# HGRN2 values projected straight into token layout, with w_in chunks reordered and the head-group schedule moved

A Trainium2 kernel in Tile, reviewed for correctness before it was run.

## The reference

~~~python
import jax, jax.numpy as jnp
from jax import lax
import numpy as np
D_MODEL = 2048
BATCH = 1
SEQ = 256
DEPTH = 1
HG_HEADS = 8
HG_KDIM = 128
HG_VDIM = 128
HG_QF = HG_HEADS * HG_KDIM
HG_WIDTH = HG_HEADS * HG_VDIM
HG_CHUNK = 64
AT_HEADS = 16
AT_KV_HEADS = 2
AT_HEAD_DIM = 64
AT_GROUP = AT_HEADS // AT_KV_HEADS
AT_WIDTH = AT_HEADS * AT_HEAD_DIM
AT_KV_WIDTH = AT_KV_HEADS * AT_HEAD_DIM
WINDOW = 128
BLOCK = 128
D_FF = 4 * D_MODEL
EPS = 1e-6
SPLIT_SIZES = (HG_QF, HG_QF, HG_WIDTH, HG_WIDTH, AT_WIDTH, AT_KV_WIDTH, AT_KV_WIDTH, D_MODEL, D_MODEL)
D_IN = sum(SPLIT_SIZES)
kernel_name = "hybrid_hgrn2_swa_sink_gated"
def rmsnorm(x, g):
    xf = x.astype(jnp.float32)
    y = xf * lax.rsqrt(jnp.mean(xf * xf, axis=-1, keepdims=True) + EPS)
    return (y * g.astype(jnp.float32)).astype(x.dtype)
def alibi_slopes(n):
    return jnp.asarray(2.0 ** (-8.0 * (np.arange(n, dtype=np.float32) + 1.0) / n), dtype=jnp.float32)
def hgrn2(q, f_logit, i, lb):
    bsz, t_len, _ = q.shape
    n_chunks = t_len // HG_CHUNK
    c = HG_CHUNK
    lb = lb.astype(jnp.float32)
    qf = jax.nn.silu(q.astype(jnp.float32))
    fg = lb + (1.0 - lb) * jax.nn.sigmoid(f_logit.astype(jnp.float32))
    kf = 1.0 - fg
    logf = jnp.log(fg)
    def chunks(a, d):
        return a.reshape(bsz, n_chunks, c, HG_HEADS, d).transpose(0, 1, 3, 2, 4)
    q_c = chunks(qf, HG_KDIM)
    k_c = chunks(kf, HG_KDIM)
    g_c = chunks(logf, HG_KDIM)
    v_c = chunks(i.astype(jnp.float32), HG_VDIM)
    cum = jnp.cumsum(g_c, axis=3)
    ref = cum[:, :, :, c // 2 - 1:c // 2]
    a = jnp.einsum('bnhck,bnhsk->bnhcs', q_c * jnp.exp(cum - ref), k_c * jnp.exp(ref - cum))
    causal = jnp.tril(jnp.ones((c, c), dtype=bool))
    a = jnp.where(causal, a, 0.0)
    o_intra = jnp.einsum('bnhcs,bnhsv->bnhcv', a, v_c)
    last = cum[:, :, :, -1:]
    q_out = q_c * jnp.exp(cum)
    k_state = k_c * jnp.exp(last - cum)
    decay_last = jnp.exp(last[:, :, :, 0, :])
    def step(state, xs):
        qo, ks, vs, dl = xs
        o = jnp.einsum('bhck,bhkv->bhcv', qo, state)
        state = dl[..., None] * state + jnp.einsum('bhck,bhcv->bhkv', ks, vs)
        return state, o
    xs = (jnp.moveaxis(q_out, 1, 0), jnp.moveaxis(k_state, 1, 0),
          jnp.moveaxis(v_c, 1, 0), jnp.moveaxis(decay_last, 1, 0))
    s0 = jnp.zeros((bsz, HG_HEADS, HG_KDIM, HG_VDIM), jnp.float32)
    _, o_inter = lax.scan(step, s0, xs)
    o = o_intra + jnp.moveaxis(o_inter, 0, 1)
    return o.transpose(0, 1, 3, 2, 4).reshape(bsz, t_len, HG_HEADS, HG_VDIM)
def swa_sinks(q, k, v, sinks):
    bsz, t_len = q.shape[0], q.shape[1]
    nb = t_len // BLOCK
    qb = q.reshape(bsz, nb, BLOCK, AT_KV_HEADS, AT_GROUP, AT_HEAD_DIM)
    pad = jnp.zeros((bsz, BLOCK, AT_KV_HEADS, AT_HEAD_DIM), k.dtype)
    def band(a):
        ap = jnp.concatenate([pad, a], axis=1).reshape(bsz, nb + 1, BLOCK, AT_KV_HEADS, AT_HEAD_DIM)
        return jnp.concatenate([ap[:, :-1], ap[:, 1:]], axis=2)
    kb = band(k)
    vb = band(v)
    scale = AT_HEAD_DIM ** -0.5
    s = jnp.einsum('bnqhgd,bnkhd->bnhgqk', qb, kb).astype(jnp.float32) * scale
    qi = jnp.arange(BLOCK)[:, None]
    kj = jnp.arange(2 * BLOCK)[None, :]
    dist = qi + BLOCK - kj
    in_band = (dist >= 0) & (dist < WINDOW)
    blk = jnp.arange(nb)[:, None, None]
    valid = in_band[None] & ((blk > 0) | (kj[None] >= BLOCK))
    slopes = alibi_slopes(AT_HEADS)
    bias = -slopes[:, None, None] * dist.astype(jnp.float32)[None]
    s = s + bias.reshape(AT_KV_HEADS, AT_GROUP, BLOCK, 2 * BLOCK)[None, None]
    s = jnp.where(valid[None, :, None, None], s, -jnp.inf)
    sink = sinks.astype(jnp.float32).reshape(AT_KV_HEADS, AT_GROUP)[None, None, :, :, None, None]
    m = jnp.maximum(jnp.max(s, axis=-1, keepdims=True), sink)
    p = jnp.exp(s - m)
    p = p / (jnp.sum(p, axis=-1, keepdims=True) + jnp.exp(sink - m))
    o = jnp.einsum('bnhgqk,bnkhd->bnqhgd', p.astype(v.dtype), vb)
    return o.reshape(bsz, t_len, AT_WIDTH)
def setup_inputs(seed: int = 0) -> dict:
    key = jax.random.key(seed)
    ks = jax.random.split(key, 14)
    f32 = jnp.float32
    L = DEPTH
    return {
        "x": jax.random.normal(ks[0], (BATCH, SEQ, D_MODEL), f32),
        "norm_mix": 1.0 + 0.1 * jax.random.normal(ks[1], (L, D_MODEL), f32),
        "w_in": jax.random.normal(ks[2], (L, D_MODEL, D_IN), f32) * D_MODEL ** -0.5,
        "lb_logits": 0.5 * jax.random.normal(ks[3], (L, HG_QF), f32),
        "hg_norm": 1.0 + 0.1 * jax.random.normal(ks[4], (L, HG_VDIM), f32),
        "q_norm": 1.0 + 0.1 * jax.random.normal(ks[5], (L, AT_HEAD_DIM), f32),
        "k_norm": 1.0 + 0.1 * jax.random.normal(ks[6], (L, AT_HEAD_DIM), f32),
        "sinks": 0.5 * jax.random.normal(ks[7], (L, AT_HEADS), f32),
        "w_hg_out": jax.random.normal(ks[8], (L, HG_WIDTH, D_MODEL), f32) * HG_WIDTH ** -0.5,
        "w_at_out": jax.random.normal(ks[9], (L, AT_WIDTH, D_MODEL), f32) * AT_WIDTH ** -0.5,
        "w_out": jax.random.normal(ks[10], (L, D_MODEL, D_MODEL), f32) * D_MODEL ** -0.5,
        "norm_ffn": 1.0 + 0.1 * jax.random.normal(ks[11], (L, D_MODEL), f32),
        "w_up": jax.random.normal(ks[12], (L, D_MODEL, D_FF), f32) * D_MODEL ** -0.5,
        "w_down": jax.random.normal(ks[13], (L, D_FF, D_MODEL), f32) * (0.5 * D_FF ** -0.5),
    }
def reference(x, norm_mix, w_in, lb_logits, hg_norm, q_norm, k_norm, sinks,
              w_hg_out, w_at_out, w_out, norm_ffn, w_up, w_down):
    bsz, t_len, _ = x.shape
    lbp = jax.nn.softmax(lb_logits.astype(jnp.float32), axis=0)
    lower_bounds = jnp.cumsum(lbp, axis=0) - lbp[0:1]
    offsets = [int(v) for v in np.cumsum(SPLIT_SIZES)[:-1]]
    for l in range(DEPTH):
        h = rmsnorm(x, norm_mix[l])
        z = h @ w_in[l]
        hq, hf, hi, hgate, aq, ak, av, g_hg, g_at = jnp.split(z, offsets, axis=-1)
        o_hg = hgrn2(hq, hf, hi, lower_bounds[l]).astype(x.dtype)
        o_hg = rmsnorm(o_hg, hg_norm[l]) * jax.nn.silu(hgate.reshape(bsz, t_len, HG_HEADS, HG_VDIM))
        y_hg = o_hg.reshape(bsz, t_len, HG_WIDTH) @ w_hg_out[l]
        qa = rmsnorm(aq.reshape(bsz, t_len, AT_HEADS, AT_HEAD_DIM), q_norm[l])
        ka = rmsnorm(ak.reshape(bsz, t_len, AT_KV_HEADS, AT_HEAD_DIM), k_norm[l])
        va = av.reshape(bsz, t_len, AT_KV_HEADS, AT_HEAD_DIM)
        y_at = swa_sinks(qa, ka, va, sinks[l]) @ w_at_out[l]
        mixed = jax.nn.sigmoid(g_hg) * y_hg + jax.nn.sigmoid(g_at) * y_at
        x = x + mixed @ w_out[l]
        h2 = rmsnorm(x, norm_ffn[l])
        x = x + jnp.square(jax.nn.relu(h2 @ w_up[l])) @ w_down[l]
    return x
_drawn_inputs = setup_inputs
def setup_inputs(seed=0):
    import zlib
    import numpy as np
    out = dict(_drawn_inputs(seed))
    spreads = {}
    factors = {'q_norm': 3.847, 'k_norm': 3.766, 'sinks': 36.931}
    for name, (base, spread) in spreads.items():
        noise = np.random.default_rng([zlib.crc32(name.encode()), seed]).standard_normal(out[name].shape)
        drawn = base * np.exp(spread * noise) if base else spread * noise
        out[name] = __import__('jax').numpy.asarray(drawn.astype(out[name].dtype))
    for name, factor in factors.items():
        out[name] = (out[name] * factor).astype(out[name].dtype)
    return out
~~~

## The kernel before

This version passed the check below.

Parts that the change does not touch are left out, as marked.

~~~python
import math
from contextlib import ExitStack
import numpy as np
import concourse.bass as bass
import concourse.tile as tile
from concourse import mybir
from concourse._compat import with_exitstack
F32 = mybir.dt.float32
F32R = mybir.dt.float32r
I32 = mybir.dt.int32
AF = mybir.ActivationFunctionType
ALU = mybir.AluOpType
AX = mybir.AxisListType
PSUM = bass.MemoryType.PSUM
P = 128
T = 256
D = 2048
KT = D // P
EPS = 1e-6
HG_HEADS = 8
AT_HEADS = 16
CHUNK = 64
D_FF = 8192
LN2 = math.log(2.0)
N_IN = 74
N_UP = D_FF // P
N_DOWN = D_FF // P
C_ID, C_DIST, C_MASK = 0, 128, 512
R_ONES, R_BLK = 0, 128
C_W = 640
R_W = 256
P_NM, P_NF, P_LB, P_HGN, P_QN, P_KN, P_SINK = 0, 16, 32, 40, 41, 42, 43
P_W = 59
# ... lines 34 to 48 left out
):
    nc = tc.nc
    ctx.enter_context(tc.manual_schedule())
    big = ctx.enter_context(tc.tile_pool(name="big", bufs=1))
    big.tile([P, 224], F32, name="pad0")
    raws = ctx.enter_context(tc.tile_pool(name="raws", bufs=4))
    split = ctx.enter_context(tc.tile_pool(name="split", bufs=3))
    ev = ctx.enter_context(tc.tile_pool(name="ev", bufs=2))
    base = ctx.enter_context(tc.tile_pool(name="base", bufs=1))
    psm = ctx.enter_context(tc.tile_pool(name="psm", bufs=4, space=PSUM))
    pss = ctx.enter_context(tc.tile_pool(name="pss", bufs=4, space=PSUM))
# ... lines 60 to 68 left out
    S_MIX = N_IN
    S_OUT = S_MIX + KT
    S_FF = S_OUT + KT
    S_END = len(chunks)
    AHEAD = 3
    N_START = 4
    T_START = 12
    START_LEAD = 4
    dg = base.tile([P, 2, 2, P], F32R, name="dg")
    cr = base.tile([P, R_W], F32R, name="cr")
    rstd = base.tile([P, T], F32, name="rstd")
    consts = base.tile([P, C_W], F32, name="consts")
    params = base.tile([P, 64], F32, name="params")[:, 0:P_W]
    lb = base.tile([P, HG_HEADS], F32, name="lb")
    omlb = base.tile([P, HG_HEADS], F32, name="omlb")
    kn8 = base.tile([P, 8], F32, name="kn8")[:, 0:1]
    r1 = base.tile([P, 8], F32, name="r1")[:, 0:2]
    sm = base.tile([P, 4, 2], F32, name="sm")
    base.tile([P, 24], F32, name="pad")
# ... lines 88 to 96 left out
    def load(i):
        if i < S_END:
            raw_of[i] = raws.tile([P, KT, P], F32, tag="raw", name=f"raw{i}")
            nc.sync.dma_start(raw_of[i], chunks[i])
    def split_hi(h):
        i, q = divmod(h, 2)
        if N_START <= i < S_END:
            hi = hi_of[h] = split.tile([P, 8, P], F32R, tag="hi", bufs=4, name=f"hi{h}")
            nc.scalar.copy(hi, raw_of[i][:, 8 * q : 8 * q + 8, :])
    def split_lo(h):
        i, q = divmod(h, 2)
        if N_START <= i < S_END:
            lo = lo_of[h] = split.tile([P, 8, P], F32R, tag="lo", bufs=3, name=f"lo{h}")
            nc.vector.tensor_sub(lo, raw_of[i][:, 8 * q : 8 * q + 8, :], hi_of[h].bitcast(F32))
    def split_act(dst, src, copy=nc.scalar.copy):
        copy(dst[..., 0, :], src)
        nc.vector.tensor_sub(dst[..., 1, :], src, dst[..., 0, :].bitcast(F32))
# ... lines 114 to 140 left out
    def psum_main(i):
        return psm.tile([P, 2 * T], F32, tag="mm", name=f"mm{i}")
    def psum_side(n):
        return pss.tile([P, 512], F32, tag="sd", name=n)
    def total(ps, n):
        t = ev.tile([P, T], F32, tag="t", name=f"t{n}")
        s = ev.tile([P, T], F32, tag="s", bufs=3, name=f"s{n}")
# ... lines 148 to 164 left out
    def open_pool(name, bufs):
        st = ExitStack()
        pools[name] = (st, st.enter_context(tc.tile_pool(name=name, bufs=bufs)))
# ... lines 168 to 170 left out
    pe_side, post = {}, {}
    def at_pe(s, f):
        pe_side.setdefault(s, []).append(f)
    def at_post(s, f):
        post.setdefault(s, []).append(f)
    acts = {}
    def new_act(key, tag):
        acts[key] = big.tile([P, KT, 2, T], F32R, tag=tag, name=key)
        return acts[key]
    hT = new_act("hT", "A")
    xs = big.tile([P, KT, 2, T], F32, tag="C", name="xs")
# ... lines 182 to 186 left out
    aqz = ap_pool.tile([P, 8, T], F32, name="aqz")
    akz = ap_pool.tile([P, T], F32, name="akz")
    avz = ap_pool.tile([P, T], F32, name="avz")
    avt = ap_pool.tile([P, 2, P], F32, name="avt")
    start = open_pool("start", 6)
    cr0 = aqz[:, 0, :]
    raw0 = [start.tile([P, KT, P], F32, bufs=1, name=f"raw{i}") for i in range(N_START)]
# ... lines 194 to 213 left out
    def x_part(lo, hi):
        for k in range(lo, hi):
            g = params[:, P_NM + k : P_NM + k + 1]
            nc.scalar.activation(hT[:, k, 0, :], xv[:, k, :], AF.Copy, scale=g)
            nc.vector.scalar_tensor_tensor(
                hT[:, k, 1, :], xv[:, k, :], g, hT[:, k, 0, :].bitcast(F32), ALU.mult, ALU.subtract
            )
    units = [(i, q) for q in range(4) for i in range(N_START)]
    start_w = {}
    def start_split(n):
        if n >= len(units):
            return
        i, q = units[n]
        if i == 0 and q > 0:
            x_part(4 * q, 4 * q + 4)
        src = raw0[i][:, 4 * q : 4 * q + 4, :]
        hi = start.tile([P, 4, P], F32R, tag="shi", name=f"shi{n}")
        lo = start.tile([P, 4, P], F32R, tag="slo", name=f"slo{n}")
        nc.scalar.copy(hi, src)
        nc.vector.tensor_sub(lo, src, hi.bitcast(F32))
        start_w[n] = hi, lo
# ... lines 235 to 239 left out
    def constants():
        nc.vector.tensor_copy(cr, cr0)
        nc.vector.tensor_scalar(kn8, kng, 0.125, None, ALU.mult)
    def lower_bounds():
        logit = params[:, P_LB : P_LB + HG_HEADS]
# ... lines 245 to 251 left out
    def sums(ps, lhsT, hi, lo):
        nc.tensor.matmul(ps, lhsT=lhsT, rhs=hi, start=True, stop=False)
        nc.tensor.matmul(ps, lhsT=lhsT, rhs=lo, start=False, stop=True)
    def norm_tok(total_sq, r):
        v, q = sm[:, 1, :], sm[:, 2, :]
# ... lines 257 to 263 left out
        for t in range(2):
            nc.scalar.activation(dg[:, 0, t, :], ident, AF.Copy, scale=r[:, t : t + 1])
            nc.vector.scalar_tensor_tensor(
                dg[:, 1, t, :], ident, r[:, t : t + 1], dg[:, 0, t, :].bitcast(F32), ALU.mult, ALU.subtract
            )
    norm_ps = {}
    def norm_pe(name):
        ps = norm_ps[name] = psum_side(f"rstd{name}")
        sums(ps[:, 0:T], ones, *(dg[:, a].rearrange("p t c -> p (t c)") for a in range(2)))
    def norm_post(name):
        nc.scalar.copy(rstd, norm_ps[name][:, 0:T])
    def squares(t):
        part = xtok[:, 8 * t : 8 * t + 8, :]
        nc.scalar.activation(part, part, AF.Square, accum_out=sm[:, 0, t : t + 1])
    at_post(7, lambda: squares(0))
    at_post(8, lambda: squares(1))
    at_post(8, lower_bounds)
    at_post(9, constants)
    at_post(9, lambda: norm_tok(sm[:, 0, :], r1))
    at_pe(10, lambda: norm_pe("1"))
    at_post(11, lambda: norm_post("1"))
    evac = {}
    def evac_z(ps, n, dst):
        s = total(ps, n)
        nc.gpsimd.tensor_mul(dst, s, rstd)
    hg = {}
    def to_hgrn():
        close_pool("start")
        hg["pool"] = hp = open_pool("hg", 1)
        hg["aT"] = [hp.tile([P, 4, P], F32, name=f"aT{i}") for i in range(2)]
        for t in hg["aT"]:
            nc.gpsimd.memset(t, 0.0)
    def group(g):
        b = 8 * g
        H = (2 * g, 2 * g + 1)
        st = {}
        def g2(n):
            return hg["pool"].tile([P, 2, T], F32, tag="g2", bufs=9, name=f"{n}_{g}")
        def g2r(n):
            return hg["pool"].tile([P, 4, P], F32R, tag="g2", bufs=9, name=f"{n}_{g}")
        def zt():
            if "z" not in st:
                st["z"] = hg["pool"].tile([P, 6, T], F32, tag="z", bufs=2, name=f"z_{g}")
            return st["z"]
        def vt():
            if "vT" not in st:
                st["vT"] = hg["pool"].tile([P, 2, T], F32, tag="vT", name=f"vT_{g}")
            return st["vT"]
        for j in range(6):
            evac[b + j] = [(1, 0, lambda ps, n, j=j: evac_z(ps, n, zt()[:, j, :]))]
        for j in range(2):
            evac[b + 6 + j] = [(1, 0, lambda ps, n, j=j: evac_z(ps, n, vt()[:, j, :]))]
        def post_sig():
            z = zt()
            sg = st["sg"] = hg["pool"].tile([P, 4, T], F32, tag="sg", name=f"sg_{g}")
            nc.scalar.activation(z[:, 0:2, :], z[:, 0:2, :], AF.Sigmoid)
            nc.scalar.activation(sg, z[:, 2:6, :], AF.Sigmoid)
        def post_fg():
            z = zt()
            for i, h in enumerate(H):
                nc.vector.tensor_scalar(
                    z[:, i, :], z[:, i, :], omlb[:, h : h + 1], lb[:, h : h + 1], ALU.mult, ALU.add
                )
            small = st["small"] = hg["pool"].tile([P, 2, T], I32, tag="g2", bufs=9, name=f"small_{g}")
            nc.vector.tensor_scalar(small, z[:, 0:2, :], 2.0**-60, None, ALU.is_lt)
        def post_ln():
            fg = zt()[:, 0:2, :]
            lf, lfb = g2("lf"), g2("lfb")
            nc.scalar.activation(lfb, fg, AF.Ln, scale=2.0**62)
            nc.scalar.activation(lf, fg, AF.Ln)
            nc.scalar.preload_act_table_set("natural_log_exp_and_others")
            st.update(lf=lf, lfb=lfb)
        def post_guard():
            z = zt()
            nc.gpsimd.tensor_scalar(st["lfb"], st["lfb"], -62.0 * LN2, None, ALU.add)
            kf = st["kf"] = g2("kf")
            nc.gpsimd.tensor_scalar(kf, z[:, 0:2, :], -1.0, 1.0, ALU.mult, ALU.add)
            nc.gpsimd.tensor_mul(z[:, 2:6, :], z[:, 2:6, :], st["sg"])
        def scan_view():
            return st["lf"].rearrange("p i (c a r) -> p (i c) a r", c=4, a=8)
        def post_pick():
            nc.vector.copy_predicated(st["lf"], st["small"], st["lfb"])
# ... lines 346 to 356 left out
        def chunked(t):
            return t.rearrange("p i (c r) -> p (i c) r", c=4)
        def post_diff():
            c = chunked(st["lf"])
            d1, d2 = st["d1"], st["d2"] = g2("d1"), g2("d2")
            nc.vector.tensor_sub(chunked(d1), c, c[:, :, 31:32].broadcast_to([P, 8, CHUNK]))
            nc.gpsimd.tensor_sub(chunked(d2), c[:, :, 63:64].broadcast_to([P, 8, CHUNK]), c)
        def post_exp1():
            en = st["en"] = g2("en")
            nc.scalar.activation(en, st["d1"], AF.Exp, scale=-1.0)
            nc.scalar.activation(st["d1"], st["d1"], AF.Exp)
        def post_exp2():
            nc.scalar.activation(st["lf"], st["lf"], AF.Exp)
            nc.scalar.activation(st["d2"], st["d2"], AF.Exp)
        def pe9():
            ps = psum_side(f"vtr_{g}")
            for t in range(2):
                for i in range(2):
                    nc.tensor.transpose(
                        ps[:, (2 * t + i) * P : (2 * t + i + 1) * P], st["vT"][:, i, t * P : (t + 1) * P], ident
                    )
            st["ps9"] = ps
        def post9():
            z, kf = zt(), st["kf"]
            q4 = z[:, 2:4, :].rearrange("p i (c r) -> p i c r", c=4)
            k4, grow, rest = (t.rearrange("p i (c r) -> p i c r", c=4) for t in (kf, st["lf"], st["d2"]))
            qq, kk, cross, carry, vtok = (g2(n) for n in ("qq", "kk", "cross", "carry", "vtok"))
            x4 = cross.rearrange("p a (i t c) -> p a i t c", i=2, t=2)
            y4 = carry.rearrange("p a (i t c) -> p a i t c", i=2, t=2)
            nc.vector.tensor_mul(qq, z[:, 2:4, :], st["d1"])
            nc.vector.tensor_mul(kk, kf, st["en"])
            nc.gpsimd.tensor_mul(x4[:, 1], k4[:, :, 0::2, :], rest[:, :, 0::2, :])
            nc.gpsimd.tensor_mul(y4[:, 0, :, 1, :], k4[:, :, 1, :], rest[:, :, 1, :])
            nc.vector.tensor_mul(x4[:, 0], q4[:, :, 1::2, :], grow[:, :, 1::2, :])
            nc.gpsimd.tensor_mul(y4[:, 1, :, 0, :], q4[:, :, 2, :], grow[:, :, 2, :])
            wide = [P, 2, CHUNK]
            nc.gpsimd.tensor_mul(y4[:, 0, :, 0, :], x4[:, 1, :, 0, :], grow[:, :, 1, 63:64].broadcast_to(wide))
            nc.gpsimd.tensor_mul(y4[:, 1, :, 1, :], x4[:, 0, :, 1, :], grow[:, :, 2, 63:64].broadcast_to(wide))
            nc.scalar.copy(vtok.rearrange("p i t -> p (i t)"), st["ps9"])
            st.update(
                qq=qq,
                kk=kk,
                x4=x4,
                y4=carry.rearrange("p a (i c) -> p a i c", i=2),
                vtok=vtok.rearrange("p i (t c) -> p (i t) c", t=2),
            )
        def pe10():
            psk = psum_side(f"kst_{g}")
            psa = psum_side(f"a_{g}")
            x4, y4 = st["x4"], st["y4"]
            for t in range(2):
                for i in range(2):
                    o = (2 * t + i) * P
                    for r in range(2):
                        tok = slice(t * P + r * CHUNK, t * P + (r + 1) * CHUNK)
                        nc.tensor.matmul(
                            psa[r * CHUNK : (r + 1) * CHUNK, o + r * CHUNK : o + (r + 1) * CHUNK],
                            lhsT=st["kk"][:, i, tok],
                            rhs=st["qq"][:, i, tok],
                            start=True,
                            stop=True,
                        )
                    nc.tensor.matmul(
                        psa[0:CHUNK, o + CHUNK : o + P], lhsT=x4[:, 1, i, t, :], rhs=x4[:, 0, i, t, :], start=True, stop=True
                    )
            for i in range(2):
                nc.tensor.transpose(psk[:, i * P : (i + 1) * P], y4[:, 0, i, :], ident)
            st.update(psk=psk, psa=psa)
        def post10():
            aT = hg["aT"][g % 2]
            kst = st["kst"] = hg["pool"].tile([P, 2, P], F32, tag="kst", name=f"kst_{g}")
            nc.scalar.copy(kst, st["psk"][:, 0:T].rearrange("p (n c) -> p n c", n=2))
            psa = st["psa"].rearrange("p (n c) -> p n c", n=4)
            for r in range(2):
                rows, cols = slice(r * CHUNK, (r + 1) * CHUNK), slice(r * CHUNK, P)
                nc.vector.copy_predicated(
                    aT[rows, :, cols],
                    mask[rows, cols].unsqueeze(1).broadcast_to([CHUNK, 4, P - r * CHUNK]),
                    psa[rows, :, cols],
                )
            st["aT"] = aT
        def pe11():
            ps = st["psS"] = psum_side(f"kv_{g}")
            for i in range(2):
                nc.tensor.matmul(
                    ps[:, i * P : (i + 1) * P], lhsT=st["kst"][:, i, :], rhs=st["vtok"][:, i, :], start=True, stop=True
                )
        def post11():
            S = st["S"] = hg["pool"].tile([P, 2, P], F32, tag="S", name=f"S_{g}")
            nc.scalar.copy(S, st["psS"][:, 0:T].rearrange("p (n c) -> p n c", n=2))
        def pe12():
            ps = psum_side(f"o_{g}")
            for i in range(2):
                for t in range(2):
                    o = i * T + t * P
                    nc.tensor.matmul(
                        ps[:, o : o + P],
                        lhsT=st["vtok"][:, 2 * t + i, :],
                        rhs=st["aT"][:, 2 * t + i, :],
                        start=True,
                        stop=t == 0,
                    )
                nc.tensor.matmul(ps[:, o : o + P], lhsT=st["S"][:, i, :], rhs=st["y4"][:, 1, i, :], start=False, stop=True)
            st["pso"] = ps
        def post12():
            o = st["o"] = hg["pool"].tile([P, 2, T], F32, tag="o", name=f"o_{g}")
            sq = st["sq"] = g2("osq")
            hi = st["sqh"] = g2r("osqh")
            ps = st["pso"].rearrange("p (i t) -> p i t", i=2)
            nc.scalar.activation(hi.rearrange("p n c -> p (n c)"), st["pso"], AF.Square)
# ... lines 467 to 477 left out
        def pe13():
            ps = psum_side(f"oms_{g}")
            sums(ps, ones, *(st[n].rearrange("p n c -> p (n c)") for n in ("sqh", "sql")))
            st["psn"] = ps
        def post13():
            st["v"] = mean_eps(st["psn"].rearrange("p (i t) -> p i t", i=2), P, g2("ov"))
        def post13b():
            st["r"] = rsqrt_start(st["v"], g2, f"o{g}")
        def post14():
            o = st["o"]
            r = rsqrt_finish(*st["r"])
            nc.vector.scalar_tensor_tensor(o, o, hgn, r, ALU.mult, ALU.mult)
        def post15():
            split_act(acts["oact"][:, 2 * g : 2 * g + 2], st["o"])
        for kind, off, f in (
            (at_post, 13, post_sig),
            (at_post, 14, post_fg),
            (at_post, 15, post_ln),
            (at_post, 16, post_guard),
            (at_post, 17, post_pick),
            (at_post, 18, post_runs),
            (at_post, 19, post_scan),
            (at_post, 20, post_diff),
            (at_pe, 20, pe9),
            (at_post, 21, post_exp1),
            (at_post, 22, post_exp2),
            (at_post, 23, post9),
            (at_pe, 25, pe10),
            (at_post, 26, post10),
            (at_pe, 27, pe11),
            (at_post, 28, post11),
            (at_pe, 29, pe12),
            (at_post, 30, post12),
            (at_post, 31, post12b),
            (at_pe, 32, pe13),
            (at_post, 33, post13),
            (at_post, 34, post13b),
            (at_post, 36, post14),
            (at_post, 37, post15),
        ):
            kind(16 * g + off + (g == 0), f)
    for g in range(4):
        group(g)
    gp = {}
    def to_gates():
        close_pool("hg")
        gp["gates"] = open_pool("gates", 1)
        gp["g"] = gp["gates"].tile([P, 2, 2 * D], F32, name="gates_t")
        gp["at"] = open_pool("at", 2)
        gp["kd"] = gp["at"].tile([P, 2, 2, T], F32R, bufs=1, name="kd")
    S_AK, S_AV, S_AQ, S_G = 32, 33, 34, 42
    T_GATES = 91
    evac[S_AK] = [(1, 0, lambda ps, n: evac_z(ps, n, akz))]
    evac[S_AV] = [(1, 0, lambda ps, n: evac_z(ps, n, avz))]
    for j in range(8):
        evac[S_AQ + j] = [(1, 0, lambda ps, n, j=j: evac_z(ps, n, aqz[:, j, :]))]
    def avpe():
        gp["avps"] = psum_side("avps")
        for t in range(2):
            nc.tensor.transpose(gp["avps"][:, t * P : (t + 1) * P], avz[:, t * P : (t + 1) * P], ident)
    def avpost():
        nc.scalar.copy(avt, gp["avps"][:, 0:T].rearrange("p (t d) -> p t d", t=2))
    at_pe(2 * S_AV + 4, avpe)
    at_post(2 * S_AV + 5, avpost)
    def qknorm(s, z, gain, n, name, late=0):
        st = {}
        def new(m, dt=F32):
            return hg["pool"].tile([P, 512], dt, tag="g2", bufs=9, name=m)[:, 0:n]
# ... lines 546 to 552 left out
        def b():
            st["ps"] = psum_side(f"nps_{name}")
            sums(st["ps"][:, 0:n], blk64, st["hi"], st["lo"])
        def c():
# ... lines 557 to 563 left out
        at_post(s + 1, a2)
        at_pe(s + 2 + late, b)
        at_post(s + 3 + late, c)
        at_post(s + 4 + late, c2)
        at_post(s + 5 + late, d)
    halves = (slice(0, 64), slice(64, P))
    def stack_k():
        kd = gp["kd"]
        for n, own in enumerate(halves):
            for r in halves:
                nc.scalar.copy(kd[r, n, 0, :], akz[own, :])
        for n, own in enumerate(halves):
            for r in halves:
                nc.vector.tensor_sub(kd[r, n, 1, :], akz[own, :], kd[own, n, 0, :].bitcast(F32))
    qs = {}
    def stack_q(j):
        t = qs[j] = gp["at"].tile([P, 2, T], F32R, tag="qs", bufs=3, name=f"qs_{j}")
        for n, own in enumerate(halves):
            nc.scalar.copy(t[own, n, :], aqz[own, j, :])
        for n, own in enumerate(halves):
            nc.vector.tensor_sub(t[halves[1 - n], n, :], aqz[own, j, :], t[own, n, :].bitcast(F32))
    qknorm(68, akz, kn8, T, "k", late=2)
    at_post(T_GATES, stack_k)
    for j, t in enumerate((74, 78, 82, 85)):
        qknorm(t, aqz[:, 2 * j : 2 * j + 2, :].rearrange("p j t -> p (j t)"), qng, 512, f"q{j}")
    def pair(j, s):
        st = {}
        heads = (j, j + 8)
        def pool():
            return gp["at"]
        def a():
            st["ps"] = []
            for n in range(2):
                ps = psum_side(f"s_{j}_{n}")
                kd = gp["kd"]
                for m in range(2):
                    nc.tensor.matmul(
                        ps[:, P : P + T], lhsT=qs[j][:, n, P:T], rhs=kd[:, n, m, :], start=m == 0, stop=m == 1
                    )
                for m in range(2):
                    nc.tensor.matmul(
                        ps[:, 0:P], lhsT=qs[j][:, n, 0:P], rhs=kd[:, n, m, 0:P], start=m == 0, stop=m == 1
                    )
                st["ps"].append(ps)
        def a2():
            sc = pool().tile([P, 2, 384], F32, tag="sc", name=f"sc_{j}")
            mx = pool().tile([P, 2, 16], F32, tag="mx", name=f"mx_{j}")[:, :, 0:2]
            for n, h in enumerate(heads):
                nc.vector.scalar_tensor_tensor(
                    sc[:, n, :],
                    dist,
                    float(np.float32(2.0 ** (-8.0 * (h + 1.0) / AT_HEADS))),
                    st["ps"][n][:, 0:384],
                    ALU.mult,
# ... lines 618 to 620 left out
            nc.vector.tensor_reduce(mx[:, :, 1:2], sc[:, :, P:384], AX.X, ALU.max)
            for n, h in enumerate(heads):
                nc.vector.tensor_scalar(
                    mx[:, n, :], mx[:, n, :], params[:, P_SINK + h : P_SINK + h + 1], -1.0, ALU.max, ALU.mult
                )
            st.update(sc=sc, mx=mx)
        def b():
            sc, mx = st["sc"], st["mx"]
            sm = pool().tile([P, 2, 16], F32, tag="sm", name=f"sm_{j}")[:, :, 0:2]
            es = pool().tile([P, 2, 16], F32, tag="es", name=f"es_{j}")[:, :, 0:2]
            for n, h in enumerate(heads):
                for q, sl in enumerate((slice(0, P), slice(P, 384))):
                    nc.scalar.activation(
# ... lines 634 to 637 left out
        def b2():
# ... lines 639 to 641 left out
            for n in range(2):
                nc.gpsimd.tensor_scalar(sc[:, n, 0:P], sc[:, n, 0:P], sm[:, n, 0:1], None, ALU.mult)
                nc.scalar.activation(sc[:, n, P:384], sc[:, n, P:384], AF.Copy, scale=sm[:, n, 1:2])
        def c():
            st["pt"] = []
            for n in range(2):
                ps = psum_side(f"pt_{j}_{n}")
                for m in range(3):
                    nc.tensor.transpose(
                        ps[:, m * P : (m + 1) * P], st["sc"][:, n, m * P : (m + 1) * P], ident
                    )
                st["pt"].append(ps)
        def c2():
            pT = pool().tile([P, 2, 384], F32, tag="pT", bufs=1, name=f"pT_{j}")
            nc.scalar.copy(pT[:, 0, :], st["pt"][0][:, 0:384])
            nc.vector.tensor_copy(pT[:, 1, :], st["pt"][1][:, 0:384])
            st["pT"] = pT
        def d():
            ps = psum_side(f"po_{j}")
            for n in range(2):
                r = slice(64 * n, 64 * n + 64)
                nc.tensor.matmul(ps[r, 0:T], lhsT=avt[:, 0, r], rhs=st["pT"][:, n, 0:T], start=True, stop=False)
            for n in range(2):
                r = slice(64 * n, 64 * n + 64)
# ... lines 666 to 680 left out
    T_SIG = 2 * S_G + 55
# ... lines 682 to 698 left out
    def mix_tok(ps, n, b):
        y = mixing[n, b] = gp["mx"].tile([P, 2, 512], F32, tag=f"y{b}", name=f"y{b}_{n}")
# ... lines 701 to 719 left out
    for n in range(4):
# ... lines 721 to 723 left out
        at_pe(done + 2, lambda n=n: mix_turn(n))
        at_post(done + 3, lambda n=n: mix_split(n))
    def open_ff():
        close_pool("mx")
# ... lines 728 to 730 left out
        gp["x2"] = p.tile([P, 2, D], F32, name="x2")
        acts["h2"] = p.tile([P, KT, 2, T], F32R, name="h2")
        gp["sq"] = p.tile([P, 512], F32, name="sqt")
        gp["ss"] = p.tile([P, 2, 4], F32, name="ss")
        gp["r2"] = p.tile([P, 2], F32, name="r2")
# ... lines 736 to 746 left out
    def turn(n):
        gp["tr"] = []
        for m in range(2):
            ps = psum_side(f"tr_{n}_{m}")
            for i in range(2):
                j = 4 * n + 2 * m + i
                for t in range(2):
                    o = (2 * i + t) * P
                    nc.tensor.transpose(ps[:, o : o + P], gp["x2"][:, t, j * P : (j + 1) * P], ident)
            gp["tr"].append(ps)
    def next_act(n):
        h2 = acts["h2"]
        for m, ps in enumerate(gp["tr"]):
            for i in range(2):
                j = 4 * n + 2 * m + i
                g = params[:, P_NF + j : P_NF + j + 1]
                src = ps[:, T * i : T * i + T]
                nc.scalar.activation(h2[:, j, 0, :], src, AF.Copy, scale=g)
                nc.vector.scalar_tensor_tensor(
                    h2[:, j, 1, :], src, g, h2[:, j, 0, :].bitcast(F32), ALU.mult, ALU.subtract
# ... lines 767 to 771 left out
    for n in range(4):
        done = 2 * (S_OUT + 4 * n + 3) + 1
        evac[S_OUT + 4 * n + 3] = [
            (1, 0, lambda ps, i, n=n: add_tok(ps, n)),
            (1, 0, lambda ps, i, n=n: square_tok(n)),
        ]
        at_pe(done + 1, lambda n=n: turn(n))
        at_post(done + 2, lambda n=n: next_act(n))
    at_post(2 * S_FF + 2, second_norm)
    at_pe(2 * S_FF + 3, lambda: norm_pe("2"))
    at_post(2 * S_FF + 4, lambda: norm_post("2"))
    def evac_up(k):
        box = {}
# ... lines 785 to 787 left out
        def q(ps, n):
            nc.scalar.activation(box["s"], box["s"], AF.Square)
            split_act(acts[f"u{k // 16}"][:, k % 16], box["s"], nc.gpsimd.tensor_copy)
        return [(1, 0, f), (1, 1, q)]
    def evac_down(n, half):
        def f(ps, i):
            add_tok(ps, n)
            if half == 1:
                for t in range(2):
                    cols = slice(512 * n, 512 * n + 512)
                    nc.sync.dma_start(out[t, :, cols], gp["x2"][:, t, cols])
        return [(1, 0, f)]
    jobs = []
    for i in range(S_G):
        jobs.append(("one", lambda: hT, evac[i]))
    for i in range(S_G, N_IN):
        c = (i - S_G) % 4
        jobs.append(("tok", lambda: hT, evac.get(i), 4 * c, c == 0, c == 3))
    for i in range(KT):
        c = i % 4
        jobs.append(("tok", lambda: acts["oact"], evac.get(S_MIX + i), 4 * c, c % 2 == 0, c % 2 == 1))
    for i in range(KT):
        c = i % 4
        jobs.append(("tok", lambda: acts["mixT"], evac.get(S_OUT + i), 4 * c, c == 0, c == 3))
    for half in range(2):
        for k in range(32):
            jobs.append(("one", lambda: acts["h2"], evac_up(k)))
        for n in range(4):
            for c in range(8):
                jobs.append(
                    (
                        "tok",
                        lambda c=c: acts[f"u{c // 4}"],
                        evac_down(n, half) if c == 7 else None,
                        4 * (c % 4),
                        c == 0,
                        c == 7,
                    )
                )
    assert len(jobs) == S_END
    ticks = list(range(2 * S_END))
    for m in (2 * S_FF,):
# ... lines 830 to 834 left out
    def finish(ef, half, tick, ps, i):
        for which, delay, f in ef or ():
            if which == half:
                due.setdefault(tick + delay, []).append(lambda f=f: f(ps, i))
    start_ps = []
    for tick in range(2 * S_END + 2):
        i, odd = divmod(tick, 2)
        if not odd:
            if i >= N_START:
                load(i + AHEAD)
            for key, tag in fresh.get(i, ()):
                new_act(key, tag)
        if tick == 2 * N_START:
# ... lines 848 to 858 left out
        if i < N_START:
            for n in (2 * tick, 2 * tick + 1):
                j, q = units[n]
                if q == 0:
                    start_ps.append(psum_main(j) if j < 2 else psum_side(f"mm{j}"))
                mm_part(start_ps[j], hT, 4 * q, *start_w.pop(n), q == 0, q == 3)
                start_split(n + START_LEAD)
                if q == 3:
                    finish(jobs[j][2], 1, T_START + j // 2, start_ps[j], j)
        elif i < S_END:
            kind, act, ef = jobs[i][:3]
            if kind == "tok":
                k0, first, last = jobs[i][3:]
                first, last = first and not odd, last and odd == 1
                if first:
                    main_ps["tok"] = [psum_main(f"{h}_{t}") for t in range(2)]
                ps = main_ps["tok"]
                mm_tok(ps, act(), k0 + 2 * odd, hi_of.pop(h), lo_of.pop(h), first, last)
            else:
                if not odd:
                    main_ps[i] = psum_side(f"mm{h}") if i == N_START + 2 else psum_main(h)
                ps = main_ps[i]
                mm_part(ps, act(), 8 * odd, hi_of.pop(h), lo_of.pop(h), not odd, odd == 1)
            t0 = tick + 1 + 2 * (i in (S_FF, S_FF + 1))
            if i < N_START + 4:
                t0 = max(t0, T_START + i // 2)
            if S_G <= i < N_IN:
                t0 = max(t0, T_GATES + 1)
            finish(ef, odd, t0, ps, i)
        for f in post.get(tick, []):
            f()
        for f in pe_side.get(tick, []):
            f()
    close_pool("ff")
_PROGRAM_INPUTS = ("xT", "x_tok", "par", "cst", "csr", "w_in_t", "w_mix_t", "w_out_t", "w_up_t", "w_down_t")
def _constants():
    c = np.zeros((P, C_W), np.float32)
    r = np.zeros((P, R_W), np.float32)
    i = np.arange(P)
    s, q = i[:, None], i[None, :]
    same = (s // CHUNK) == (q // CHUNK)
    neg = np.float32(-3.0e38)
    own = np.where(s >= q, -(s - q), neg)
    prev = np.where(q > s, -(s + P - q), neg)
    c[:, C_ID : C_ID + P] = np.eye(P, dtype=np.float32)
    c[:, C_DIST : C_DIST + P] = own
    c[:, C_DIST + P : C_DIST + 2 * P] = prev
# ... lines 906 to 908 left out
    r[:, R_BLK : R_BLK + P] = same
    return c, r
def _tiles(w):
    k, f = w.shape
    return np.ascontiguousarray(w.reshape(k // P, P, f // P, P).transpose(2, 1, 0, 3))
def _rows(w):
    k, f = w.shape
    w = w.reshape(k // (4 * P), 4, P, f // 512, 512).transpose(3, 0, 2, 1, 4)
    return np.ascontiguousarray(w).reshape(-1, P, KT, P)
def _layout(inputs):
    g = {n: np.asarray(v) for n, v in inputs.items()}
    x = g["x"].reshape(T, D)
    xT = np.ascontiguousarray(x.reshape(T, KT, P).transpose(2, 1, 0))
    par = np.empty((P, P_W), np.float32)
    par[:, P_NM : P_NM + KT] = g["norm_mix"].reshape(KT, P).T
    par[:, P_NF : P_NF + KT] = g["norm_ffn"].reshape(KT, P).T
    par[:, P_LB : P_LB + HG_HEADS] = g["lb_logits"].reshape(HG_HEADS, P).T
    par[:, P_HGN] = g["hg_norm"].reshape(P)
    par[:, P_QN] = np.tile(g["q_norm"].reshape(64), 2)
    par[:, P_KN] = np.tile(g["k_norm"].reshape(64), 2)
    par[:, P_SINK : P_SINK + AT_HEADS] = g["sinks"].reshape(1, AT_HEADS)
    perm = np.concatenate(
        [np.concatenate([np.arange(64 * j, 64 * j + 64), np.arange(64 * (j + 8), 64 * (j + 8) + 64)]) for j in range(8)]
    )
    o_q, o_f, o_i, o_g, o_aq, o_ak, o_av, o_hg = 0, 1024, 2048, 3072, 4096, 5120, 5248, 5376
    order = []
    for gr in range(4):
        for o in (o_f, o_q, o_g, o_i):
            order.append(np.arange(o + 256 * gr, o + 256 * gr + 256))
    order.append(np.arange(o_ak, o_ak + 128))
    order.append(np.arange(o_av, o_av + 128))
    order.append(o_aq + perm)
    order = np.concatenate(order)
    w_in = g["w_in"].reshape(D, -1)
    w_in_t = np.concatenate([_tiles(w_in[:, order]), _rows(w_in[:, o_hg:])], axis=0)
    w_mix = np.concatenate([g["w_hg_out"].reshape(1024, D), g["w_at_out"].reshape(1024, D)[perm]], axis=0)
    w_down = g["w_down"].reshape(2, D_FF // 2, D)
    w_down_t = np.concatenate([_rows(w_down[0]), _rows(w_down[1])], axis=0)
    cst, csr = _constants()
    return {
        "xT": xT,
        "x_tok": np.ascontiguousarray(x.reshape(2, P, D)),
        "par": par,
        "cst": cst,
        "csr": csr,
        "w_in_t": w_in_t,
        "w_mix_t": _rows(w_mix),
        "w_out_t": _rows(g["w_out"].reshape(D, D)),
        "w_up_t": _tiles(g["w_up"].reshape(D, D_FF)),
        "w_down_t": w_down_t,
    }
def kernel(**inputs):
# ... lines 961 to 964 left out
    args = [
        nc.dram_tensor(n, arrays[n].shape, mybir.dt.from_np(arrays[n].dtype), kind="ExternalInput").ap()
        for n in _PROGRAM_INPUTS
    ]
    out = nc.dram_tensor("out", (2, P, D), F32, kind="ExternalOutput").ap()
    with tile.TileContext(nc) as tc:
        trunk_kernel(tc, *args, out)
    r = _run(nc, [arrays], core_ids=[0])
    return np.ascontiguousarray(r.results[0]["out"]).reshape(1, T, D)
~~~

## The change

The change computes the HGRN2 value projection with tokens on partitions, using the row-form "tok" matmul already used for the gates. This removes the per-group PE transposes of `vT` and their PSUM evacuation. Two 512-wide value blocks, each serving two head groups, are scaled by `r1` as they leave PSUM. The `w_in` chunks are re-packed so that the attention key and value come early, at chunks 6 and 7, and key normalisation moves to tick 30. Group start ticks are re-derived through `HG_AT` and `HG_LATE`.

~~~diff
--- before.py
+++ after.py
@@ -292,10 +292,20 @@
         hg["pool"] = hp = open_pool("hg", 1)
         hg["aT"] = [hp.tile([P, 4, P], F32, name=f"aT{i}") for i in range(2)]
         for t in hg["aT"]:
             nc.gpsimd.memset(t, 0.0)
+    HG_AT = (0, 12, 18, 28)
+    HG_LATE = (1, 0, 4, 0)
+    S_V = (8, 24)
+    vts = {}
+    def evac_v(ps, n):
+        v = vts[n] = hg["pool"].tile([P, 2, 512], F32, tag="vt", name=f"vt_{n}")
+        for t in range(2):
+            nc.scalar.activation(v[:, t, :], ps[t], AF.Copy, scale=r1[:, t : t + 1])
+    for n in range(2):
+        evac[S_V[n] + 3] = [(1, 0, lambda ps, i, n=n: evac_v(ps, n))]
     def group(g):
-        b = 8 * g
+        b = HG_AT[g]
         H = (2 * g, 2 * g + 1)
         st = {}
         def g2(n):
             return hg["pool"].tile([P, 2, T], F32, tag="g2", bufs=9, name=f"{n}_{g}")
@@ -304,16 +314,13 @@
         def zt():
             if "z" not in st:
                 st["z"] = hg["pool"].tile([P, 6, T], F32, tag="z", bufs=2, name=f"z_{g}")
             return st["z"]
-        def vt():
-            if "vT" not in st:
-                st["vT"] = hg["pool"].tile([P, 2, T], F32, tag="vT", name=f"vT_{g}")
-            return st["vT"]
+        def vtok(t, i):
+            o = (2 * (g % 2) + i) * P
+            return vts[g // 2][:, t, o : o + P]
         for j in range(6):
             evac[b + j] = [(1, 0, lambda ps, n, j=j: evac_z(ps, n, zt()[:, j, :]))]
-        for j in range(2):
-            evac[b + 6 + j] = [(1, 0, lambda ps, n, j=j: evac_z(ps, n, vt()[:, j, :]))]
         def post_sig():
             z = zt()
             sg = st["sg"] = hg["pool"].tile([P, 4, T], F32, tag="sg", name=f"sg_{g}")
             nc.scalar.activation(z[:, 0:2, :], z[:, 0:2, :], AF.Sigmoid)
@@ -367,21 +374,13 @@
             nc.scalar.activation(st["d1"], st["d1"], AF.Exp)
         def post_exp2():
             nc.scalar.activation(st["lf"], st["lf"], AF.Exp)
             nc.scalar.activation(st["d2"], st["d2"], AF.Exp)
-        def pe9():
-            ps = psum_side(f"vtr_{g}")
-            for t in range(2):
-                for i in range(2):
-                    nc.tensor.transpose(
-                        ps[:, (2 * t + i) * P : (2 * t + i + 1) * P], st["vT"][:, i, t * P : (t + 1) * P], ident
-                    )
-            st["ps9"] = ps
         def post9():
             z, kf = zt(), st["kf"]
             q4 = z[:, 2:4, :].rearrange("p i (c r) -> p i c r", c=4)
             k4, grow, rest = (t.rearrange("p i (c r) -> p i c r", c=4) for t in (kf, st["lf"], st["d2"]))
-            qq, kk, cross, carry, vtok = (g2(n) for n in ("qq", "kk", "cross", "carry", "vtok"))
+            qq, kk, cross, carry = (g2(n) for n in ("qq", "kk", "cross", "carry"))
             x4 = cross.rearrange("p a (i t c) -> p a i t c", i=2, t=2)
             y4 = carry.rearrange("p a (i t c) -> p a i t c", i=2, t=2)
             nc.vector.tensor_mul(qq, z[:, 2:4, :], st["d1"])
             nc.vector.tensor_mul(kk, kf, st["en"])
@@ -391,15 +390,13 @@
             nc.gpsimd.tensor_mul(y4[:, 1, :, 0, :], q4[:, :, 2, :], grow[:, :, 2, :])
             wide = [P, 2, CHUNK]
             nc.gpsimd.tensor_mul(y4[:, 0, :, 0, :], x4[:, 1, :, 0, :], grow[:, :, 1, 63:64].broadcast_to(wide))
             nc.gpsimd.tensor_mul(y4[:, 1, :, 1, :], x4[:, 0, :, 1, :], grow[:, :, 2, 63:64].broadcast_to(wide))
-            nc.scalar.copy(vtok.rearrange("p i t -> p (i t)"), st["ps9"])
             st.update(
                 qq=qq,
                 kk=kk,
                 x4=x4,
                 y4=carry.rearrange("p a (i c) -> p a i c", i=2),
-                vtok=vtok.rearrange("p i (t c) -> p (i t) c", t=2),
             )
         def pe10():
             psk = psum_side(f"kst_{g}")
             psa = psum_side(f"a_{g}")
@@ -438,9 +435,9 @@
         def pe11():
             ps = st["psS"] = psum_side(f"kv_{g}")
             for i in range(2):
                 nc.tensor.matmul(
-                    ps[:, i * P : (i + 1) * P], lhsT=st["kst"][:, i, :], rhs=st["vtok"][:, i, :], start=True, stop=True
+                    ps[:, i * P : (i + 1) * P], lhsT=st["kst"][:, i, :], rhs=vtok(0, i), start=True, stop=True
                 )
         def post11():
             S = st["S"] = hg["pool"].tile([P, 2, P], F32, tag="S", name=f"S_{g}")
             nc.scalar.copy(S, st["psS"][:, 0:T].rearrange("p (n c) -> p n c", n=2))
@@ -450,9 +447,9 @@
                 for t in range(2):
                     o = i * T + t * P
                     nc.tensor.matmul(
                         ps[:, o : o + P],
-                        lhsT=st["vtok"][:, 2 * t + i, :],
+                        lhsT=vtok(t, i),
                         rhs=st["aT"][:, 2 * t + i, :],
                         start=True,
                         stop=t == 0,
                     )
@@ -497,9 +494,8 @@
             (at_post, 17, post_pick),
             (at_post, 18, post_runs),
             (at_post, 19, post_scan),
             (at_post, 20, post_diff),
-            (at_pe, 20, pe9),
             (at_post, 21, post_exp1),
             (at_post, 22, post_exp2),
             (at_post, 23, post9),
             (at_pe, 25, pe10),
@@ -514,9 +510,9 @@
             (at_post, 34, post13b),
             (at_post, 36, post14),
             (at_post, 37, post15),
         ):
-            kind(16 * g + off + (g == 0), f)
+            kind(2 * b + off + HG_LATE[g], f)
     for g in range(4):
         group(g)
     gp = {}
     def to_gates():
@@ -524,9 +520,9 @@
         gp["gates"] = open_pool("gates", 1)
         gp["g"] = gp["gates"].tile([P, 2, 2 * D], F32, name="gates_t")
         gp["at"] = open_pool("at", 2)
         gp["kd"] = gp["at"].tile([P, 2, 2, T], F32R, bufs=1, name="kd")
-    S_AK, S_AV, S_AQ, S_G = 32, 33, 34, 42
+    S_AK, S_AV, S_AQ, S_G = 6, 7, 34, 42
     T_GATES = 91
     evac[S_AK] = [(1, 0, lambda ps, n: evac_z(ps, n, akz))]
     evac[S_AV] = [(1, 0, lambda ps, n: evac_z(ps, n, avz))]
     for j in range(8):
@@ -581,9 +577,9 @@
         for n, own in enumerate(halves):
             nc.scalar.copy(t[own, n, :], aqz[own, j, :])
         for n, own in enumerate(halves):
             nc.vector.tensor_sub(t[halves[1 - n], n, :], aqz[own, j, :], t[own, n, :].bitcast(F32))
-    qknorm(68, akz, kn8, T, "k", late=2)
+    qknorm(30, akz, kn8, T, "k")
     at_post(T_GATES, stack_k)
     for j, t in enumerate((74, 78, 82, 85)):
         qknorm(t, aqz[:, 2 * j : 2 * j + 2, :].rearrange("p j t -> p (j t)"), qng, 512, f"q{j}")
     def pair(j, s):
@@ -798,9 +794,13 @@
                     nc.sync.dma_start(out[t, :, cols], gp["x2"][:, t, cols])
         return [(1, 0, f)]
     jobs = []
     for i in range(S_G):
-        jobs.append(("one", lambda: hT, evac[i]))
+        c = i - S_V[i >= S_V[1]]
+        if 0 <= c < 4:
+            jobs.append(("tok", lambda: hT, evac.get(i), 4 * c, c == 0, c == 3))
+        else:
+            jobs.append(("one", lambda: hT, evac[i]))
     for i in range(S_G, N_IN):
         c = (i - S_G) % 4
         jobs.append(("tok", lambda: hT, evac.get(i), 4 * c, c == 0, c == 3))
     for i in range(KT):
@@ -930,18 +930,27 @@
     perm = np.concatenate(
         [np.concatenate([np.arange(64 * j, 64 * j + 64), np.arange(64 * (j + 8), 64 * (j + 8) + 64)]) for j in range(8)]
     )
     o_q, o_f, o_i, o_g, o_aq, o_ak, o_av, o_hg = 0, 1024, 2048, 3072, 4096, 5120, 5248, 5376
-    order = []
-    for gr in range(4):
-        for o in (o_f, o_q, o_g, o_i):
-            order.append(np.arange(o + 256 * gr, o + 256 * gr + 256))
-    order.append(np.arange(o_ak, o_ak + 128))
-    order.append(np.arange(o_av, o_av + 128))
-    order.append(o_aq + perm)
-    order = np.concatenate(order)
     w_in = g["w_in"].reshape(D, -1)
-    w_in_t = np.concatenate([_tiles(w_in[:, order]), _rows(w_in[:, o_hg:])], axis=0)
+    def heads(gr):
+        return _tiles(w_in[:, np.concatenate([np.arange(o + 256 * gr, o + 256 * gr + 256) for o in (o_f, o_q, o_g)])])
+    def values(n):
+        return _rows(w_in[:, o_i + 512 * n : o_i + 512 * n + 512])
+    w_in_t = np.concatenate(
+        [
+            heads(0),
+            _tiles(w_in[:, o_ak : o_hg]),
+            values(0),
+            heads(1),
+            heads(2),
+            values(1),
+            heads(3),
+            _tiles(w_in[:, o_aq + perm]),
+            _rows(w_in[:, o_hg:]),
+        ],
+        axis=0,
+    )
     w_mix = np.concatenate([g["w_hg_out"].reshape(1024, D), g["w_at_out"].reshape(1024, D)[perm]], axis=0)
     w_down = g["w_down"].reshape(2, D_FF // 2, D)
     w_down_t = np.concatenate([_rows(w_down[0]), _rows(w_down[1])], axis=0)
     cst, csr = _constants()
~~~

## The check

The check is the build for the chip, then a run in the instruction-level simulator with its race detector on. The run must end, and the outputs must be finite and agree with the reference within bounds. The ways it can end:

A. it passes
B. a data race: two accesses to the same memory (SBUF, PSUM or DRAM) that nothing orders, a PSUM bank conflict among them
C. a semaphore race: a wait that different increments can meet, or an increment or clear that is not ordered with a wait and can change what the wait sees
D. deadlock or hang: instructions wait on each other for ever, whether the build finds the cycle, the simulator stops, or the run times out
E. NaN or inf turns up in an output or on the way
F. wrong values: finite, but they differ from the reference by more than the check allows
G. a read of memory that was never written or still holds another tile's data, or an access out of bounds
H. the build refuses the kernel: no space, an operand or instruction that the hardware rules do not allow, or a check of the builder such as low-precision accumulation
I. the chip stops the program with an error

## The review, before the run

**Weight order (safe).** The packing gives heads(0) at 0–5, ak and av at 6–7, values(0) at 8–11, and heads(1) at 12–17. Then come heads(2) at 18–23, values(1) at 24–27, heads(3) at 28–33 and aq at 34–41. This matches `HG_AT`, `S_V`, `S_AK, S_AV, S_AQ`. `_rows` of a 2048×512 slice gives exactly four chunks, and every "one" job finds an `evac[i]`.

**Value layout (safe).** `vtok(t, i)` selects tokens of block t and columns `(2*(g%2)+i)*P`, the same values as the old `2*t+i` index. `r1` is per token on partitions and is written at tick 9; `evac_v` first runs at tick 24.

**`vt`, one slot (safe).** `vt_1` is written at tick 56. The last read of `vt_0` is group 1's `pe12` at 24+29 = 53. Group 0's `pe11` at 28 follows the write at 24.

**PSUM (safe).** The tok pair allocated at tick 16 takes main slots freed at 12 and 14. The pair at 48 takes slots freed before it. One 512-column fp32 output fills one bank, as the Trainium skill's "PSUM — Partial Sum Buffer" allows. The accumulation flags follow the gate jobs.

**Early ak/av (safe).** They are evacuated at 15 and 16, `avpe` runs at 18, and key normalisation at 30–35 sits in a quiet stretch.

**`z`, `sg`, `kst`, `S`, `o` (safe between groups).** Group bases become 1, 24, 40, 56, so the spacing is never below the old 15. SBUF for the pool grows by about 2 KB, and the earlier `start` pool is larger.

**Group 3 against the end of the `hg` pool (worst place).** Its base moved from 48 to 56, because `kind(2 * b + off + HG_LATE[g], f)` has b = 28. So `post13b` runs at 90, `post14` at 92 and `post15` at 93. Before, the last two were at 84 and 85.

`T_GATES = 91` did not move. `at_post(T_GATES, stack_k)` reads `gp["kd"]`, which only `to_gates` creates, after `close_pool("hg")`. So `hg` is closed by tick 91 while `o_3` and its rsqrt tiles are still needed at 92 and 93.

If reuse of the region waits for every accessor of the old tiles, the first ScalarE copy into `kd` at 91 waits for `post15`. That step's `nc.scalar.copy` stands behind it on the same in-order engine, so this is a cycle. If reuse does not wait, `post14` reads bytes handed to `gates` and `at`.

**`g2`, nine slots (second bad place).** The q norms still start at 74, 78, 82 and 85, but group 3's peak moved from 71 to 79, into them. By tick 79 group 3 holds `lf`, `kf`, `d1`, `d2`, `en`: five. Norm q0 (`c` at 77, `c2` at 78) holds its mean and probably two rsqrt tiles until `d` at 79. Norm q1 at 78 probably takes a square and its rounded high part.

That is about ten before `qq`, `kk`, `cross`, `carry` ask for theirs. Group callbacks are registered first, so `post9` precedes q0's `d` within tick 79. `qq` on VectorE would then wait for slots released only by later instructions: q0's `d`, or `post9` itself after `qq`. Dropping `vtok` saves one slot, but that slot was asked for at the end of `post9`, when others were already free. The helper bodies are not shown, so this count is an estimate; the tick collision is certain.

With `tc.manual_schedule()` the order appears to be the code's order, so nothing can move `post14` ahead of the close.

**Numerics.** The values use the same split matmul, with the scale applied by `AF.Copy`; no new risk.

Least trusted: group 3's ticks 79–93 against the nine `g2` slots and the pool close at 91. A builder check on use after close, or a stale read, are the other ways this could surface.

A 0.11, B 0.06, C 0.01, D 0.55, E 0.02, F 0.04, G 0.11, H 0.09, I 0.01

Forecast: D.

## The result

The version deadlocked.

~~~text
DeadlockException: Deadlock detected!
Tile nq_q1_2444 (needed by I-2447, InstTensorTensor from kernel.py::545) is waiting for a slot of tag 'g2' of pool 'hg' (bufs=9); all of that tag's slots are held by d1_3_2375, d2_3_2376, en_3_2404, kf_3_2241, lf_3_2207, nh_q1_2445, nv_q0_2407, r_nq0_2439, t_nq0_2440.
Tile raw45_2623 (needed by I-2624, InstDMACopy from kernel.py::100) is waiting for a slot of tag 'raw' of pool 'raws' (bufs=4); all of that tag's slots are held by raw41_2344, raw42_2409, raw43_2485, raw44_2554.
Tile hi85_2556 (needed by I-2557, InstTensorCopy from kernel.py::105) is waiting for a slot of tag 'hi' of pool 'split' (bufs=4); all of that tag's slots are held by hi81_2411, hi82_2448, hi83_2487, hi84_2516.
If the tiles on a line above must be live at the same time, raise bufs= for their tag or give some of them another tag.
  line 979, in kernel: with tile.TileContext(nc) as tc:
~~~

## The repair

A later version passed the same check. Against the failing version:

~~~diff
--- before.py
+++ after.py
@@ -302,21 +302,21 @@
         for t in range(2):
             nc.scalar.activation(v[:, t, :], ps[t], AF.Copy, scale=r1[:, t : t + 1])
     for n in range(2):
         evac[S_V[n] + 3] = [(1, 0, lambda ps, i, n=n: evac_v(ps, n))]
     def group(g):
         b = HG_AT[g]
         H = (2 * g, 2 * g + 1)
         st = {}
         def g2(n):
-            return hg["pool"].tile([P, 2, T], F32, tag="g2", bufs=9, name=f"{n}_{g}")
+            return hg["pool"].tile([P, 2, T], F32, tag="g2", bufs=13, name=f"{n}_{g}")
         def g2r(n):
-            return hg["pool"].tile([P, 4, P], F32R, tag="g2", bufs=9, name=f"{n}_{g}")
+            return hg["pool"].tile([P, 4, P], F32R, tag="g2", bufs=13, name=f"{n}_{g}")
         def zt():
             if "z" not in st:
                 st["z"] = hg["pool"].tile([P, 6, T], F32, tag="z", bufs=2, name=f"z_{g}")
             return st["z"]
         def vtok(t, i):
             o = (2 * (g % 2) + i) * P
             return vts[g // 2][:, t, o : o + P]
         for j in range(6):
             evac[b + j] = [(1, 0, lambda ps, n, j=j: evac_z(ps, n, zt()[:, j, :]))]
@@ -325,19 +325,19 @@
             sg = st["sg"] = hg["pool"].tile([P, 4, T], F32, tag="sg", name=f"sg_{g}")
             nc.scalar.activation(z[:, 0:2, :], z[:, 0:2, :], AF.Sigmoid)
             nc.scalar.activation(sg, z[:, 2:6, :], AF.Sigmoid)
         def post_fg():
             z = zt()
             for i, h in enumerate(H):
                 nc.vector.tensor_scalar(
                     z[:, i, :], z[:, i, :], omlb[:, h : h + 1], lb[:, h : h + 1], ALU.mult, ALU.add
                 )
-            small = st["small"] = hg["pool"].tile([P, 2, T], I32, tag="g2", bufs=9, name=f"small_{g}")
+            small = st["small"] = hg["pool"].tile([P, 2, T], I32, tag="g2", bufs=13, name=f"small_{g}")
             nc.vector.tensor_scalar(small, z[:, 0:2, :], 2.0**-60, None, ALU.is_lt)
         def post_ln():
             fg = zt()[:, 0:2, :]
             lf, lfb = g2("lf"), g2("lfb")
             nc.scalar.activation(lfb, fg, AF.Ln, scale=2.0**62)
             nc.scalar.activation(lf, fg, AF.Ln)
             nc.scalar.preload_act_table_set("natural_log_exp_and_others")
             st.update(lf=lf, lfb=lfb)
         def post_guard():
@@ -516,35 +516,35 @@
         group(g)
     gp = {}
     def to_gates():
         close_pool("hg")
         gp["gates"] = open_pool("gates", 1)
         gp["g"] = gp["gates"].tile([P, 2, 2 * D], F32, name="gates_t")
         gp["at"] = open_pool("at", 2)
         gp["kd"] = gp["at"].tile([P, 2, 2, T], F32R, bufs=1, name="kd")
     S_AK, S_AV, S_AQ, S_G = 6, 7, 34, 42
-    T_GATES = 91
+    T_GATES = 93
     evac[S_AK] = [(1, 0, lambda ps, n: evac_z(ps, n, akz))]
     evac[S_AV] = [(1, 0, lambda ps, n: evac_z(ps, n, avz))]
     for j in range(8):
         evac[S_AQ + j] = [(1, 0, lambda ps, n, j=j: evac_z(ps, n, aqz[:, j, :]))]
     def avpe():
         gp["avps"] = psum_side("avps")
         for t in range(2):
             nc.tensor.transpose(gp["avps"][:, t * P : (t + 1) * P], avz[:, t * P : (t + 1) * P], ident)
     def avpost():
         nc.scalar.copy(avt, gp["avps"][:, 0:T].rearrange("p (t d) -> p t d", t=2))
     at_pe(2 * S_AV + 4, avpe)
     at_post(2 * S_AV + 5, avpost)
     def qknorm(s, z, gain, n, name, late=0):
         st = {}
         def new(m, dt=F32):
-            return hg["pool"].tile([P, 512], dt, tag="g2", bufs=9, name=m)[:, 0:n]
+            return hg["pool"].tile([P, 512], dt, tag="g2", bufs=13, name=m)[:, 0:n]
         def a():
             sq, hi = st["sq"], st["hi"] = new(f"nq_{name}"), new(f"nh_{name}", F32R)
             nc.scalar.activation(hi, z, AF.Square)
             nc.gpsimd.tensor_mul(sq, z, z)
         def a2():
             st["lo"] = new(f"nl_{name}", F32R)
             nc.vector.tensor_sub(st["lo"], st["sq"], st["hi"].bitcast(F32))
         def b():
             st["ps"] = psum_side(f"nps_{name}")
@@ -667,19 +667,19 @@
         at_pe(s, a)
         at_post(s + 1, a2)
         at_post(s + 2, b)
         at_post(s + 3, b2)
         at_pe(s + 5, c)
         at_post(s + 6, c2)
         at_pe(s + 8, d)
         at_post(s + 9, d2)
     for j in range(8):
-        pair(j, 93 + 6 * j)
+        pair(j, 95 + 6 * j)
     T_SIG = 2 * S_G + 55
     def evac_gate(ps, n):
         for t in range(2):
             dst = gp["g"][:, t, 512 * n : 512 * n + 512]
             nc.scalar.activation(dst, ps[t], AF.Sigmoid if n >= 6 else AF.Copy, scale=r1[:, t : t + 1])
     def sig_gate(n):
         for t in range(2):
             v = gp["g"][:, t, 512 * n : 512 * n + 512]
             nc.scalar.activation(v, v, AF.Sigmoid)
~~~

## Which parts matter

Each of these was run through the same check:

- only the part of the repair at lines 311 to 313 (from `return hg["pool"].tile([P, 2, T], F32, tag="g2", bufs=9, name=f"{n}_{g`) of the failing version: was refused by the build ("AssertionError: In a pool, same tags must have the same bufs, align_bytes and offset, but bufs 13 != 9 or align_bytes 32 != 32 or offset None != None for g2 /   line 980, in kernel: trunk_kernel(tc, *args, out) /   line 889, in trunk_kernel: f()")
- only the part of the repair at lines 334 to 334 (from `small = st["small"] = hg["pool"].tile([P, 2, T], I32, tag="g2", bufs=9`) of the failing version: was refused by the build ("AssertionError: In a pool, same tags must have the same bufs, align_bytes and offset, but bufs 9 != 13 or align_bytes 32 != 32 or offset None != None for g2 /   line 980, in kernel: trunk_kernel(tc, *args, out) /   line 889, in trunk_kernel: f()")
- only the part of the repair at lines 541 to 541 (from `return hg["pool"].tile([P, 512], dt, tag="g2", bufs=9, name=m)[:, 0:n]`) of the failing version: was refused by the build ("AssertionError: In a pool, same tags must have the same bufs, align_bytes and offset, but bufs 13 != 9 or align_bytes 32 != 32 or offset None != None for g2 /   line 980, in kernel: trunk_kernel(tc, *args, out) /   line 889, in trunk_kernel: f()")
- the repair without its part at lines 311 to 313 (from `return hg["pool"].tile([P, 2, T], F32, tag="g2", bufs=9, name=f"{n}_{g`) of the failing version: was refused by the build ("AssertionError: In a pool, same tags must have the same bufs, align_bytes and offset, but bufs 9 != 13 or align_bytes 32 != 32 or offset None != None for g2 /   line 980, in kernel: trunk_kernel(tc, *args, out) /   line 889, in trunk_kernel: f()")
- the repair without its part at lines 334 to 334 (from `small = st["small"] = hg["pool"].tile([P, 2, T], I32, tag="g2", bufs=9`) of the failing version: was refused by the build ("AssertionError: In a pool, same tags must have the same bufs, align_bytes and offset, but bufs 13 != 9 or align_bytes 32 != 32 or offset None != None for g2 /   line 980, in kernel: trunk_kernel(tc, *args, out) /   line 889, in trunk_kernel: f()")
- the repair without its part at lines 525 to 525 (from `T_GATES = 91`) of the failing version: deadlocked ("DeadlockException: Deadlock detected! / Tile raw51_2935 (needed by I-2936, InstDMACopy from kernel.py::100) is waiting for a slot of tag 'raw' of pool 'raws' (bufs=4); all of that tag's slots are held by raw47_2738, raw48_2784, raw49_2843, raw50_2886. / If the tiles on a line above must be live at the same time, raise bufs= for their tag or give some of them another tag.")

## Why

The fault is a schedule collision on the `g2` tag: group 3 moved eight ticks later and the q norms did not. `HG_AT` gives it b = 28, so `kind(2 * b + off + HG_LATE[g], f)` starts from base 56 where the old expression gave 48. The norms still start at `enumerate((74, 78, 82, 85))`.

First writes, in code order:

- Tick 71, `post_ln`: `lf_3`. Tick 72, `post_guard`: `kf_3`. Tick 76, `post_diff`: `d1_3` and `d2_3`. Tick 77, `post_exp1`: `en_3`. That is five.
- Norm q0, started at 74, writes its mean `nv_q0` at 77 (`c`). Its tiles `r_nq0` and `t_nq0` follow at 78 (`c2`). That is eight.
- Norm q1 starts at 78. Its `nc.scalar.activation(hi, z, AF.Square)` takes the ninth slot for `nh_q1`. The next line, `nc.gpsimd.tensor_mul(sq, z, z)`, needs a tenth for `nq_q1`. That is the named line 545.

These nine are exactly the holders in the message. Everything that would release one comes later in the code:

- `post9` at 79 is the last user of group 3's five. Its GpSimd reads of `kf_3`, `lf_3` and `d2_3` stand behind the waiter on GpSimd. `d1_3` and `en_3` are read by the products into `qq` and `kk`, which need `g2` slots themselves. Their first writes come after `nq_q1`'s, so they cannot overtake it.
- q0's `d` at 79 was registered after `post9`, so it follows `post9` in that tick.
- q1's `a2` at 79 needs `nq_q1` itself, and so do its sums at 80.

The contents of q0's `c` and `c2`, and the engine order of its `d`, are inferred from the tile names and numbers, because those bodies are left out. Before the change `post9` of group 3 ran at 71, ahead of the first q norm at 74.

The `raw45` and `hi85` lines are knock-on. `hi81` is still held, which fits the tensor engine standing at q1's sums in tick 80, if half-chunk number and tick agree there.

**The repair.** `bufs=13` at all four `g2` allocations, which the repair changes in three parts, removes this wait, since the tenth tile now has a slot. The three parts act as one: each alone, and the repair without 311 to 313 or without 334, was refused for unequal `bufs`. The repair without 541 was not run, but the same rule applies.

There was a second fault behind the first. The repair without `T_GATES = 93` has 13 slots and still deadlocked. That message has no `g2` line, only `raw51` waiting on `raw47` to `raw50`. The likely cycle starts from `post14` and `post15` of group 3, now at 92 and 93. With 91, `stack_k` writes `kd` at 91 and gate evacuation may start at 92. Both are in pools opened by `to_gates` after `close_pool("hg")`, while `o_3` still lives in `hg`. A ScalarE write that waits for that space stands ahead of the `nc.scalar.copy` in `post15`. At 93, `post15` comes before `stack_k` within the tick because it was registered first. The message does not name those tiles, so this is inference.

Both parts are cures: one gives the live tiles room, the other puts the last use before the reuse. `pair(j, 95 + 6 * j)` keeps the old distance of two from `T_GATES`; whether it is needed was not run. Neither were 10 to 12 slots, 92 for `T_GATES`, or later q norms.

The weight reordering and the token-layout values are unchanged in the version that passed.

## On a chip

The build finds the cycle, so no program reaches a chip. A program with the same circular waits would hang there, since the Trainium skill's "Debugging Trainium Hangs" lists unsatisfiable semaphore waits as a cause of hangs; no run on a chip is shown.

## The review in hindsight

The forecast was right, and the deciding step was the `g2` count: "By tick 79 group 3 holds `lf`, `kf`, `d1`, `d2`, `en`: five", plus q0's mean and two rsqrt tiles, plus q1's square and its rounded high part. Those ten are the nine holders and the one waiter of the message.

Two real flaws remain. The review placed the wait at `qq` on VectorE in tick 79. Its own total of ten against nine already blocks the tenth tile, one tick earlier: q1's square on GpSimd. It also ranked the count second behind the pool close at 91, though the slot wait comes at an earlier tick; calling the count an estimate was right, since the helper bodies were not shown.

The pool close was not the first failure, but leaving `T_GATES` at 91 was a real fault. With 13 slots and `T_GATES` still at 91 the build deadlocked again, as the review's argument about `post15` standing behind the first write to `kd` would predict. The message there does not name the tiles.

## What to carry to other kernels

When a group of work moves to later ticks, list the fixed ticks that did not move with it, and recount the live tiles of every shared tag at each new overlap. Count in order of first write: the first tile beyond `bufs` is the waiter. Then check each release that comes later in the code: if all of them stand behind the waiting instruction, on its engine where `tc.manual_schedule()` fixes the order or through a tile that must be written first, the wait cannot end. Check pool closes against the new last use as well: here, curing the slot shortage left a second deadlock until `T_GATES` moved too. A tag's `bufs` must be changed at every place that allocates it.
